# A change to a kernel

A Trainium2 kernel in raw Bass. Each change is traced through the code before it is run; then its result is given, and at the end why.

## The inputs

From the reference program:

~~~python
D_MODEL = 1024
BATCH = 1
SEQ = 512
DEPTH = 1
D_MIX = D_MODEL
GDN_HEADS = 4
GDN_DK = 128
GDN_DV = 128
GDN_QK = GDN_HEADS * GDN_DK
GDN_V = GDN_HEADS * GDN_DV
GDN_CONV = 4
GDN_CHUNK = 64
CF_CH = D_MIX - GDN_V
CF_KERNEL = 31
N_EXPERTS = 32
TOP_K = 4
D_FF = D_MODEL
SWIGLU_LIMIT = 7.0
SWIGLU_ALPHA = 1.702
MOE_BLOCK = 128
NORM_EPS = 1e-6
OFF_Q = 0
OFF_K = OFF_Q + GDN_QK
OFF_V = OFF_K + GDN_QK
OFF_Z = OFF_V + GDN_V
OFF_B = OFF_Z + GDN_V
OFF_A = OFF_B + GDN_HEADS
OFF_CF = OFF_A + GDN_HEADS
IN_COLS = OFF_CF + 2 * CF_CH
kernel_name = "hybrid_gdn_conformer_moe_block"
_drawn_inputs = setup_inputs
def setup_inputs(seed: int = 0) -> dict:
    key = jax.random.key(seed)
    ks = jax.random.split(key, 20)
    f32 = jnp.float32
    nrm = lambda k, shape, sc: jax.random.normal(k, shape, f32) * sc
    return {
        "x": jax.random.normal(ks[0], (BATCH, SEQ, D_MODEL), f32),
        "attn_norm_w": 1.0 + nrm(ks[1], (DEPTH, D_MODEL), 0.02),
        "w_in": nrm(ks[2], (DEPTH, D_MODEL, IN_COLS), D_MODEL ** -0.5),
        "gdn_conv_w": nrm(ks[3], (DEPTH, GDN_CONV, 2 * GDN_QK + GDN_V), GDN_CONV ** -0.5),
        "gdn_a_log": jnp.log(jax.random.uniform(ks[4], (DEPTH, GDN_HEADS), f32, 1.0, 16.0)),
        "gdn_dt_bias": nrm(ks[5], (DEPTH, GDN_HEADS), 0.1),
        "gdn_norm_w": 1.0 + nrm(ks[6], (DEPTH, GDN_DV), 0.02),
        "cf_dw_w": nrm(ks[7], (DEPTH, CF_KERNEL, CF_CH), CF_KERNEL ** -0.5),
        "cf_dw_b": nrm(ks[8], (DEPTH, CF_CH), 0.02),
        "cf_ln_w": 1.0 + nrm(ks[9], (DEPTH, CF_CH), 0.02),
        "cf_ln_b": nrm(ks[10], (DEPTH, CF_CH), 0.02),
        "w_out": nrm(ks[11], (DEPTH, D_MIX, D_MODEL), D_MIX ** -0.5),
        "ffn_norm_w": 1.0 + nrm(ks[12], (DEPTH, D_MODEL), 0.02),
        "w_router": nrm(ks[13], (DEPTH, D_MODEL, N_EXPERTS), D_MODEL ** -0.5),
        "b_router": nrm(ks[14], (DEPTH, N_EXPERTS), 0.01),
        "w_gate_up": nrm(ks[15], (DEPTH, N_EXPERTS, D_MODEL, 2 * D_FF), D_MODEL ** -0.5),
        "b_gate_up": nrm(ks[16], (DEPTH, N_EXPERTS, 2 * D_FF), 0.02),
        "w_down": nrm(ks[17], (DEPTH, N_EXPERTS, D_FF, D_MODEL), D_FF ** -0.5),
        "b_down": nrm(ks[18], (DEPTH, N_EXPERTS, D_MODEL), 0.02),
        "final_norm_w": 1.0 + nrm(ks[19], (D_MODEL,), 0.02),
    }
def setup_inputs(seed=0):
    import zlib
    import numpy as np
    out = dict(_drawn_inputs(seed))
    spreads = {}
    factors = {'gdn_dt_bias': 4.383, 'b_gate_up': 5.714, 'b_down': 6.606, 'final_norm_w': 2.831}
    for name, (base, spread) in spreads.items():
        noise = np.random.default_rng([zlib.crc32(name.encode()), seed]).standard_normal(out[name].shape)
        drawn = base * np.exp(spread * noise) if base else spread * noise
        out[name] = __import__('jax').numpy.asarray(drawn.astype(out[name].dtype))
    for name, factor in factors.items():
        out[name] = (out[name] * factor).astype(out[name].dtype)
    return out
~~~

## The kernel

This version passes the check below. Parts that the changes do not touch are left out, as marked.

~~~python
from contextlib import ExitStack
import concourse.bass as bass
from concourse import mybir
F32 = mybir.dt.float32
I32 = mybir.dt.int32
BF16 = mybir.dt.bfloat16
ALU = mybir.AluOpType
ACT = mybir.ActivationFunctionType
AX_X = mybir.AxisListType.X
P = 128
CHUNK = 64
TOP_K = 4
# ... lines 13 to 15 left out
GROUP = 32
GROUPS = 4
CAP = GROUP * GROUPS
STAGES = 4
def block_kernel(nc, x, attn_norm_w, w_in, gdn_conv_w, gdn_a_log, gdn_dt_bias, gdn_norm_w, cf_dw_w, cf_dw_b,
                 cf_ln_w, cf_ln_b, w_out, ffn_norm_w, w_router, b_router, w_gate_up, b_gate_up, w_down,
                 b_down, final_norm_w, out):
    _, SEQ, D = x.shape
# ... lines 24 to 29 left out
    E = w_router.shape[2]
    T = SEQ // P
    KC = D // P
    CT = CF // P
    TH = T * H
    HALF = D // 2
    QD = D // 4
# ... lines 37 to 40 left out
    SLOT = 2 * D
    NR_ROWS = SEQ
    PAST = 4 * SEQ
    ROUNDS_MAX = -(-SEQ // CAP)
# ... lines 45 to 49 left out
    with ExitStack() as ctx:
# ... lines 51 to 54 left out
        ring = sb("ring", 8 * SLOT)
        dslots = sb("dslots", 4 * SLOT)
        rows = sb("rows", T * D)
        hbuf = sb("hbuf", T * D)
        wq = sb("wq", 8 * 512)
# ... lines 60 to 66 left out
        ffnw = sb("ffnw", D)
# ... lines 68 to 70 left out
        idx = sb("idx", STAGES * GROUPS, I32)
        idx_in, idx_out = sb("idx_in", GROUPS, I32), sb("idx_out", GROUPS, I32)
# ... lines 73 to 77 left out
        def view(t, start, *dims):
            n = 1
            for d in dims:
                n *= d
            v = t[:, start:start + n]
            names = "abcd"[:len(dims)]
            if len(dims) > 1:
                v = v.rearrange(f"p ({' '.join(names)}) -> p {' '.join(names)}",
                                **{names[i]: dims[i] for i in range(1, len(dims))})
            return v
        xr = view(rows, 0, T, D)
# ... lines 89 to 91 left out
        x2 = view(hbuf, 0, T, D)
        wqT = view(wq, 0, H, 2 * T, P)
        bgu_rows = wq[0:E, 0:2 * D]
# ... lines 95 to 100 left out
        assert o0 <= 4 * SLOT
        xn = view(convbuf, 0, 2, D)
        thbuf = convbuf[:, 2 * (SEQ + CONV - 1):]
        o0 = 2 * D
# ... lines 105 to 109 left out
        xnT = [view(qkbuf, D * i, KC, P) for i in range(2)]
# ... lines 111 to 119 left out
        lmask = {s: consts[:, (8 + i) * P:(9 + i) * P] for i, s in enumerate(LEVELS)}
# ... lines 121 to 140 left out
        dtb, nA, bro = take(H), take(H), take(E)
        thb, beta, betah, ya, ym, ye, yl, gg = (take(T, H) for _ in range(8))
        gc, eg, ge, kts = (take(T, H) for _ in range(4))
        gtB = take(2, TH)
        rso, rsl = take(H), take(H)
        ss2, rstd2 = take(T), take(T)
        lg = take(E)
        m8, e4, pr4, sums = take(8), take(TOP_K), take(TOP_K), take(2)
        lgd, hits = take(E), take(E)
        pos = take(T, E)
        slot_gate = take(STAGES, GROUPS)
        rnd = take(8)
        rowf = take(GROUPS)
        fold = take(2 * H)
        leftf, cnt = take(E), take(E)
        assert off[0] <= 1600, off[0]
        Gm = view(kbg, 0, T, E)
        Gr = view(kbg, 2 * T * E + 8, T, E)
        Msk = kbg[:, T * E:T * E + T * E // 2].bitcast(BF16).rearrange("p (t e) -> p t e", t=T)
        i8 = kbg[:, 2 * T * E:2 * T * E + 8]
        S = view(sqbuf, 0, H, P)
        vn = view(sqbuf, SEQ, H, P)
        osb = [view(dslots, CT * (SEQ + PAD) + CT * SEQ + i * SEQ, H, P) for i in range(2)]
        osq = view(dslots, CT * (SEQ + PAD) + CT * SEQ + 2 * SEQ, H, P)
        mixT = [view(dslots, CT * (SEQ + PAD) + CT * SEQ + (3 + i) * SEQ, H, P) for i in range(2)]
        normrow = view(dslots, CT * (SEQ + PAD) + CT * SEQ + 5 * SEQ, P)
        router = take(KC, E)
        assert off[0] <= 2048, off[0]
        lgT = vbuf[:, 0:P]
        GT = vbuf[0:E, :]
        bdn = intra[0:E, 0:D]
        ab_sb = thbuf[:, 0:SEQ]
        prow = qkbuf[0:52, 0:CF]
        xg = view(wq, 0, GROUPS, QD)
        xT = view(wq, CAP * 8, GROUPS, KC * GROUP)
        hidT = view(wq, CAP * 16, GROUPS, 2, KC * GROUP)
        sg = view(zrows, 0, GROUPS, KC * GROUP)
        u2 = view(zrows, CAP * 8, GROUPS, KC * GROUP)
# ... lines 179 to 184 stand in the diff
        xn_dram = nc.dram_tensor("xn_rows", [NR_ROWS, D], F32, kind="Internal").ap()
        acc_dram = nc.dram_tensor("acc_rows", [NR_ROWS, D], F32, kind="Internal").ap()
        xn_q = xn_dram.rearrange("r (j n) -> (r j) n", j=4)
        acc_q = acc_dram.rearrange("r (j n) -> (r j) n", j=4)
        x_in = [sem(f"x_in{t}") for t in range(T)]
        xres_in = [sem(f"xres_in{t}") for t in range(T)]
        slot_in = [sem(f"slot_in{i}") for i in range(12)]
        param_in, gate_in, bias_in, late_in, wr_in = (sem(n) for n in
                                                      ("param_in", "gate_in", "bias_in", "late_in", "wr_in"))
        fin_in = [sem(f"fin_in{t}") for t in range(T)]
        acc_out, last_out = sem("acc_out"), sem("last_out")
        xn_out = [sem(f"xn_out{i}") for i in range(2)]
        act_self, dve_self, pool_self = sem("act_self"), sem("dve_self"), sem("pool_self")
        consts_ready, masks_ready = sem("consts_ready"), sem("masks_ready")
        params_turned, params_ready, bias_turned, bias_ready = (sem(n) for n in (
            "params_turned", "params_ready", "bias_turned", "bias_ready"))
        rstdx_ready, xs_ready, x_turned, h_act, h_dve = (sem(n) for n in (
            "rstdx_ready", "xs_ready", "x_turned", "h_act", "h_dve"))
        ab_done, ab_copied, ab_turned, g_ready, gsum_done, gc_ready = (sem(n) for n in (
            "ab_done", "ab_copied", "ab_turned", "g_ready", "gsum_done", "gc_ready"))
        cnt_read = sem("cnt_read")
        ab_dve, ab_act, ga_ready, fold_ready = sem("ab_dve"), sem("ab_act"), sem("ga_ready"), sem("fold_ready")
        proj_done, proj_act, proj_dve = (sem(n) for n in ("proj_done", "proj_act", "proj_dve"))
        conv_ready, tanh_ready, silu_ready, sq_ready = (sem(n) for n in (
            "conv_ready", "tanh_ready", "silu_ready", "sq_ready"))
        ssum_done, rs_ready, norm_ready = sem("ssum_done"), sem("rs_ready"), sem("norm_ready")
        gcb_done, kk_done, qk_done, kv_turned = (sem(n) for n in ("gcb_done", "kk_done", "qk_done", "kv_turned"))
        diff_ready, dec_ready, dmask_ready, egb_ready = (sem(n) for n in (
            "diff_ready", "dec_ready", "dmask_ready", "egb_ready"))
        a_ready, in_ready, kv_ready, qd_ready = (sem(n) for n in ("a_ready", "in_ready", "kv_ready", "qd_ready"))
        p_done, p_ready, xx_done, xx_ready = (sem(n) for n in ("p_done", "p_ready", "xx_done", "xx_ready"))
        uw_done, uw_ready = sem("uw_done"), sem("uw_ready")
        cacc_ready, mean_done, xc_ready, csq_ready, var_done, crs_ready, cy_ready, cth_ready, cmix_ready = (
            sem(n) for n in ("cacc_ready", "mean_done", "xc_ready", "csq_ready", "var_done", "crs_ready",
                             "cy_ready", "cth_ready", "cmix_ready"))
        ws_done, vn_ready, su_done, s_ready, o_done, o_copied = (sem(n) for n in (
            "ws_done", "vn_ready", "su_done", "s_ready", "o_done", "o_copied"))
        osq_ready, oss_ready, ors_ready, mix_ready, mix_turned, mixT_ready = (sem(n) for n in (
# ... lines 223 to 230 left out
        hot_ready, idx_done, idx_ready, gathered, xt_ready = (sem(n) for n in (
            "hot_ready", "idx_done", "idx_ready", "gathered", "xt_ready"))
        gu_used, hid_ready, g2_ready, sg_ready, act_ready = (sem(n) for n in (
            "gu_used", "hid_ready", "g2_ready", "sg_ready", "act_ready"))
        d_used, y_ready, scattered, y_last = sem("d_used"), sem("y_ready"), sem("scattered"), sem("y_last")
        d_last = [sem(f"d_last{g}") for g in range(GROUPS)]
        fss_ready, fin_ready, pool_step, landed = (sem(n) for n in ("fss_ready", "fin_ready", "pool_step",
                                                                    "landed"))
# ... lines 239 to 266 left out
        LAST_ORDER = (0, 2, 3, 1)
# ... lines 268 to 275 left out
        def unit_ap(u):
            return view(ring, (u % 8) * SLOT, KC, 256) if u < NU - 2 else view(ring, (u % 8) * SLOT, 4, 512)
        def tokens_left(engine, i):
            return engine.value_load(left[0:1, bass.ds(i, 1)], min_val=0, max_val=SEQ)
# ... lines 280 to 287 left out
        def _(sp):
            sp.dma_start(xr[:, 0, :], x2d[0:P, :]).then_inc(x_in[0], 16)
            for i, v in enumerate((cf_dw_b, cf_ln_w, cf_ln_b)):
# ... lines 291 to 296 left out
            for u in range(NU):
# ... lines 298 to 304 left out
                sp.dma_start(unit_ap(u), src).then_inc(slot_in[u % 8], 16)
            for i in range(4):
                sp.wait_ge(proj_done, LAST_TILE[4 + i] + 1)
                sp.dma_start(view(ring, (4 + i) * SLOT, 2, D), wout[:, 2 * i:2 * i + 2, :]).then_inc(
                    slot_in[4 + i], 16)
            def gate_up(i, c):
                e = i % E
                src = w_gate_up[0, e].rearrange("(p c) n -> p c n", c=KC)[:, c, :]
                sp.dma_start(view(ring, c * SLOT, SLOT), src).then_inc(slot_in[c], 16)
            def down_rows(e, u):
                return w_down[0, e].rearrange("(p c) n -> p c n", c=KC)[:, 2 * u:2 * u + 2, :]
            def down(i, u):
                e = i % E
                sp.dma_start(view(dslots, u * SLOT, 2, D), down_rows(e, u)).then_inc(slot_in[8 + u], 16)
# ... lines 319 to 327 left out
            for u in range(4):
                if u == 2:
                    sp.wait_ge(gathered, 16 * GROUPS)
# ... lines 331 to 336 left out
            with sp.Fori(2, m + 2) as i:
# ... lines 338 to 343 left out
            for u in range(4):
                sp.wait_ge(gu_used, m * KC + (KC + 2 * u + 2))
                sp.dma_start(view(ring, u * SLOT, 2, D), down_rows(E - 1, u)).then_inc(slot_in[u], 16)
            sp.wait_ge(scattered, m * (16 * GROUPS) + 32 * GROUPS)
# ... lines 348 to 355 left out
        def _(pool):
# ... lines 357 to 393 left out
            own.mark(nc.gpsimd.iota(thr, pattern=[[CAP, ROUNDS_MAX - 1]], base=CAP, channel_multiplier=0,
# ... lines 395 to 397 left out
            own.mark(nc.gpsimd.iota(view(slot_no, 0, GROUPS, 4, GROUP),
                                    pattern=[[GROUP, GROUPS], [0, 4], [1, GROUP]], base=1, channel_multiplier=0,
                                    allow_small_or_imprecise_dtypes=True))
            for j in range(4):
                a = GROUP * j
                own.settle()
                own.mark(nc.gpsimd.memset(past[a:a + GROUP, :], float(PAST + j)))
# ... lines 405 to 427 left out
            pool.wait_ge(xc_ready, CT)
            for j in range(CT):
                nc.gpsimd.tensor_tensor(ubuf[:, j, 0:SEQ], cacc[:, j, :], cacc[:, j, :], ALU.mult).then_inc(
                    csq_ready, 1)
            for t in range(T):
                pool.wait_ge(o_copied, 2 * t + 2)
                if t >= 1:
                    pool.wait_ge(oss_ready, t)
                nc.gpsimd.tensor_tensor(osq, osb[t % 2], osb[t % 2], ALU.mult).then_inc(osq_ready, 1)
            tgv = view(tg, 0, T, E, 5)
            def split(t):
                g, r = Gm[:, t, :], Gr[:, t, :]
                part = lambda k: tgv[:, t, :, k:k + 1].rearrange("p e o -> p (e o)")
                pool.wait_ge(gm_ready, t + 1)
                own.mark(nc.gpsimd.tensor_copy(part(2), g))
                own.settle()
                own.mark(nc.gpsimd.tensor_tensor(r, g, part(2), ALU.subtract))
                own.settle()
                own.mark(nc.gpsimd.tensor_copy(part(3), r))
                own.settle()
                own.mark(nc.gpsimd.tensor_tensor(r, r, part(3), ALU.subtract))
                own.settle()
                nc.gpsimd.tensor_copy(part(4), r).then_inc(tg_ready, 1)
            for t in range(T):
                if t == T - 1:
                    split(t - 1)
                pool.wait_ge(xn_ready, t + 1)
                pool.dma_start(xn_dram[t * P:(t + 1) * P, :], xn[:, t % 2, :]).then_inc(xn_out[t % 2], 16)
                if 1 <= t < T - 1:
                    split(t - 1)
            split(T - 1)
            for i in range(2):
                pool.wait_ge(xn_out[i], 16 * T // 2)
            def fetch_rows(now, stage, copies):
                nc.gpsimd.tensor_copy(now[:, :], idx[:, bass.ds(stage * GROUPS, GROUPS)]).then_inc(rows_known, 1)
                pool.wait_ge(rows_known, copies)
                pool.sem_inc(pool_step, 1)
            def gather(g):
# ... lines 466 to 475 stand in the diff
            def full_or_idle(i, full, empty):
                tokens = tokens_left(pool, i)
                with pool.If(tokens > 2 * GROUP):
                    full(2)
                    with pool.If(tokens > 3 * GROUP):
                        full(3)
                    with pool.Else():
                        empty(3)
                with pool.Else():
                    empty(2)
                    empty(3)
            pool.wait_ge(idx_ready, 1)
            fetch_rows(idx_in, 0, 1)
            for g in range(GROUPS):
                gather(g)
            for t in range(T):
                pool.wait_ge(acc_ready, t + 1)
                pool.dma_start(acc_dram[t * P:(t + 1) * P, :], x2[:, t, :]).then_inc(acc_out, 16)
            pool.wait_ge(idx_ready, 2)
            pool.wait_ge(xt_ready, 1)
            fetch_rows(idx_in, 1, 2)
            for g in range(GROUPS):
                gather(g)
            pool.wait_ge(acc_out, 16 * T)
            pool.wait_ge(route_ready, 1)
            m = visits_less_two(pool)
            pool.sem_inc(landed, 1)
            pool.wait_ge(idx_ready, 3)
            pool.wait_ge(xt_ready, 2)
# ... lines 505 to 511 stand in the diff
                fetch_rows(idx_in, (i + 2) % STAGES, i * 2 + 2)
                for g in range(2):
                    gather(g)
                full_or_idle(i + 2, gather, lambda g: idle(g - 2, gathered))
                pool.wait_ge(y_ready, i + 1)
                pool.sem_inc(pool_step, 1)
                fetch_rows(idx_out, (i - 1) % STAGES, i * 2 + 3)
                for g in range(2):
                    scatter(g)
# ... lines 521 to 532 stand in the diff
            own = Own(act, act_self)
            A = nc.scalar.activation
            act.preload_act_table_set("natural_log_exp_and_others")
            act.dma_start(prow[0:TAPS, :], cf_dw_w[0]).then_inc(param_in, 16)
            act.dma_start(wab, win[:, :, OFF_BA:OFF_BA + 2 * H]).then_inc(gate_in, 16)
            act.dma_start(dtb, gdn_dt_bias[0:1, :].to_broadcast([P, H])).then_inc(gate_in, 16)
            act.dma_start(nA, gdn_a_log[0:1, :].to_broadcast([P, H])).then_inc(gate_in, 16)
            act.wait_ge(consts_ready, 1)
            for t in range(T):
                act.wait_ge(x_in[t], 16)
                own.mark(A(zrows[:, (t % 2) * D:(t % 2) * D + D], xr[:, t, :], ACT.Square,
                           accum_out=ssx[:, t:t + 1]))
                own.settle()
                own.mark(A(rstdx[:, t:t + 1], ssx[:, t:t + 1], ACT.Ln, bias=epst, scale=1.0 / D))
                own.settle()
                A(rstdx[:, t:t + 1], rstdx[:, t:t + 1], ACT.Exp, scale=-0.5).then_inc(rstdx_ready, 1)
            act.dma_start(bgu_rows, b_gate_up[0]).then_inc(bias_in, 16)
            act.dma_start(router, w_router[0].rearrange("(c p) e -> p c e", p=P)).then_inc(wr_in, 16)
            act.dma_start(bro, b_router[0:1, :].to_broadcast([P, E])).then_inc(wr_in, 16)
            act.dma_start(ffnw[:, :], ffn_norm_w[0:1, :].to_broadcast([P, D])).then_inc(wr_in, 16)
            act.wait_ge(params_ready, 1)
            for c in range(0, KC, 2):
                act.wait_ge(x_turned, c + 1)
                A(hT[:, c, :], bank[c][:, :], ACT.Copy, scale=PT[:, c % CT, 46 + c // CT:47 + c // CT]
                  ).then_inc(h_act, 1)
            act.wait_ge(ab_done, 1)
            A(ab_sb, bank[3][:, :], ACT.Copy).then_inc(ab_copied, 1)
            act.wait_ge(ab_turned, 1)
            act.wait_ge(gate_in, 48)
            act.wait_ge(ab_dve, 1)
            A(thb, view(bank[4], 0, T, 2 * H)[:, :, 0:H], ACT.Tanh, scale=0.5).then_inc(ab_act, 1)
            act.preload_act_table_set("natural_log_exp_and_others")
            own.mark(A(nA, nA, ACT.Exp))
            own.mark(A(ye, ya, ACT.Exp, scale=-1.0))
            own.settle()
            A(yl, ye, ACT.Ln, bias=one1).then_inc(ab_act, 1)
            act.wait_ge(gsum_done, 1)
            act.wait_ge(gc_ready, 1)
# ... lines 571 to 573 left out
            def tile_copy(s):
# ... lines 575 to 583 left out
                elif kind == "qkv":
# ... lines 585 to 588 left out
                    A(preb[i % 2][:, CONV - 1:], bank_of(s)[:, :], ACT.Copy).then_inc(proj_act, 1)
# ... lines 590 to 617 left out
            def gdn(h, k):
# ... lines 619 to 627 left out
                if k == GDN_STEPS - 1:
                    act.wait_ge(uw_done, h + 1)
                    A(uval[:, h, :, :], view(bank[3], 0, T, P), ACT.Copy).then_inc(uw_ready, 1)
                    w = view(bank[4], 0, T, 2, CHUNK)
                    d = wqT[:, h, :, :].rearrange("p (t f) c -> p t f c", f=2)
                    A(d[:, :, 0, 0:CHUNK], w[:, :, 0, :], ACT.Copy).then_inc(uw_ready, 1)
                    A(d[:, :, 1, CHUNK:P], w[:, :, 1, :], ACT.Copy).then_inc(uw_ready, 1)
            for s in range(NT + 1):
# ... lines 636 to 645 left out
                if s == 5:
                    act.wait_ge(bias_turned, 1)
                    A(bgu.rearrange("p a b -> p (a b)"), bank[5][:, :], ACT.Copy).then_inc(bias_ready, 1)
# ... lines 649 to 658 left out
            def o_copy(n):
# ... lines 660 to 664 left out
                A(osb[t % 2][b:b + CHUNK, :, :], view(bank[3 + n % 2], 0, H, P)[ob:ob + CHUNK, :, :],
                  ACT.Copy).then_inc(o_copied, 1)
# ... lines 667 to 673 left out
            def mixT_copy(t):
# ... lines 675 to 677 left out
                A(mixT[t % 2], view(bank[6], 0, H, P), ACT.Copy).then_inc(mixT_ready, 1)
            def x2_square(t):
                act.wait_ge(x2_ready, t + 1)
                own.mark(A(zrows[:, 0:D], x2[:, t, :], ACT.Square, accum_out=ss2[:, t:t + 1]))
                own.settle()
            def x2_rstd(t):
                own.mark(A(rstd2[:, t:t + 1], ss2[:, t:t + 1], ACT.Ln, bias=epst, scale=1.0 / D))
                own.settle()
                A(rstd2[:, t:t + 1], rstd2[:, t:t + 1], ACT.Exp, scale=-0.5).then_inc(rstd2_ready, 1)
            def xnT_copy(t):
# ... lines 688 to 690 left out
                ins = A(xnT[t % 2][:, 0:4, :], view(bank[3], 0, 4, P), ACT.Copy)
                if t < T - 1:
                    ins = A(xnT[t % 2][:, 4:8, :], view(bank[4], 0, 4, P), ACT.Copy)
                ins.then_inc(xnT_ready, 1)
            def lgT_copy(t):
# ... lines 696 to 698 left out
                A(lgT, bank[5][:, 0:P], ACT.Copy).then_inc(lgT_copied, 1)
# ... lines 700 to 725 left out
            x2_rstd(0)
            xnT_copy(0)
            x2_square(1)
            x2_rstd(1)
            mixT_copy(3)
            lgT_copy(0)
            x2_square(2)
            x2_rstd(2)
            xnT_copy(1)
            top_exp(0)
            lgT_copy(1)
            xnT_copy(2)
            top_exp(1)
            lgT_copy(2)
            top_exp(2)
            x2_square(3)
            xnT_copy(3)
            x2_rstd(3)
            lgT_copy(3)
            top_exp(3)
            act.wait_ge(gt_done, 1)
            A(GT, bank[7][0:E, :], ACT.Copy).then_inc(gt_copied, 1)
            act.wait_ge(route_ready, 1)
            m = visits_less_two(act)
            def results(stage):
                gates = slot_gate.rearrange("p s g -> p (s g)")
                for g in range(GROUPS):
                    ins = A(yb[:, g, :], bank[4 + g // 2][:, (g % 2) * QD:(g % 2 + 1) * QD], ACT.Copy,
                            scale=gates[:, bass.ds(stage * GROUPS + g, 1)])
                ins.then_inc(y_ready, 1)
            def sigmoid_gate(visit):
                act.wait_ge(g2_ready, visit)
                A(sg, g2, ACT.Sigmoid, scale=ALPHA).then_inc(sg_ready, 1)
            act.sem_inc(y_ready, 1)
            sigmoid_gate(1)
            with act.Fori(1, m + 2) as i:
                sigmoid_gate(i + 1)
# ... lines 763 to 772 stand in the diff
            act.preload_act_table_set("natural_log_exp_and_others")
            for t in range(T):
                act.wait_ge(fin_in[t], 16)
                A(zrows[:, (t % 2) * D:(t % 2 + 1) * D], fin[:, t, :], ACT.Square, accum_out=ssx[:, t:t + 1]
                  ).then_inc(fss_ready, 1)
                act.wait_ge(fss_ready, 3 * t + 1)
                A(ssx[:, t:t + 1], ssx[:, t:t + 1], ACT.Ln, bias=epst, scale=1.0 / D).then_inc(fss_ready, 1)
                act.wait_ge(fss_ready, 3 * t + 2)
                A(rstdx[:, t:t + 1], ssx[:, t:t + 1], ACT.Exp, scale=-0.5).then_inc(fss_ready, 1)
        @block.vector
        def _(dve):
            own = Own(dve, dve_self)
            V = nc.vector
            bcm = lambda m: m.rearrange("p (o c) -> p o c", o=1).to_broadcast([P, T, P])
            dve.wait_ge(consts_ready, 1)
            V.tensor_reduce(fold, ident.rearrange("p (j k) -> p k j", j=4)[:, 0:2 * H, :], AX_X, ALU.add
                            ).then_inc(fold_ready, 1)
            dve.wait_ge(params_turned, 1)
            own.mark(V.tensor_copy(PT[:, :, 0:50], view(bank[3], 0, CT, 64)[:, :, 0:50]))
            own.settle()
            own.mark(V.tensor_scalar(PT[:, :, 0:TAPS], PT[:, :, 0:TAPS], 0.5, None, ALU.mult))
            own.mark(V.tensor_scalar(PT[:, :, 32:34], PT[:, :, 32:34], 0.5, None, ALU.mult))
            own.settle()
            dve.sem_inc(params_ready, 1)
            for t in range(T):
                dve.wait_ge(rstdx_ready, t + 1)
                V.tensor_scalar(xr[:, t, :], xr[:, t, :], rstdx[:, t:t + 1], None, ALU.mult).then_inc(xs_ready, 1)
            for c in range(1, KC, 2):
                dve.wait_ge(x_turned, c + 1)
                V.tensor_scalar(hT[:, c, :], bank[c][:, :], PT[:, c % CT, 46 + c // CT:47 + c // CT], None,
                                ALU.mult).then_inc(h_dve, 1)
            dve.wait_ge(ab_turned, 1)
            dve.wait_ge(gate_in, 48)
            own.mark(V.tensor_tensor(ym, view(bank[4], 0, T, 2 * H)[:, :, H:2 * H],
                                     dtb.rearrange("p (o h) -> p o h", o=1).to_broadcast([P, T, H]), ALU.add))
            own.settle()
            V.scalar_tensor_tensor(out=ya, in0=ym, scalar=-1.0, in1=ym, op0=ALU.mult, op1=ALU.max
                                   ).then_inc(ab_dve, 1)
# ... lines 811 to 826 left out
            dve.sem_inc(gc_ready, 1)
# ... lines 828 to 835 left out
            def taps(n, j_max):
                for _ in range(n):
# ... lines 838 to 850 left out
                    if k == TAPS - 1:
                        own.settle()
                        dve.sem_inc(cacc_ready, 1)
# ... lines 854 to 895 left out
            def level(h, s):
                dve.wait_ge(p_done, 5 * h + LEVELS.index(s))
                V.tensor_tensor(Pm, view(bank[5], 0, T, P), bcm(lmask[s]), ALU.mult).then_inc(p_ready, 1)
            def level_x(h, s):
                k = LEVELS.index(s)
# ... lines 901 to 905 left out
            def gdn(h, k):
# ... lines 907 to 916 left out
                if k == 1:
# ... lines 918 to 926 left out
                    dve.sem_inc(qd_ready, 1)
# ... lines 928 to 946 left out
                if k == 3:
# ... lines 948 to 953 left out
                    dve.sem_inc(kv_ready, 1)
# ... lines 955 to 1045 left out
            def residual(t):
# ... lines 1047 to 1050 left out
                own.mark(V.tensor_tensor(x2[:, t, HALF:D], pair[1][:, :], x2[:, t, HALF:D], ALU.add))
                own.settle()
                dve.sem_inc(x2_ready, 1)
# ... lines 1054 to 1061 left out
            def route(t):
# ... lines 1063 to 1075 left out
                dve.sem_inc(mx_ready, 1)
# ... lines 1077 to 1115 left out
            for t in range(T):
                own.mark(V.memset(tgv[:, t * E:(t + 1) * E, 0:1], float(4 * t * P - PAST)))
# ... lines 1118 to 1122 left out
            dve.sem_inc(tg_ready, 1)
# ... lines 1124 to 1142 left out
            def hot(e):
                for t in range(T):
                    V.tensor_scalar(ohv[:, t, :], slot_no[:, :], pos[:, t, bass.ds(e, 1)], None,
                                    ALU.is_equal).then_inc(hot_ready, 1)
            def lower(e):
                V.tensor_scalar(pos[:, :, bass.ds(e, 1)], pos[:, :, bass.ds(e, 1)], float(-CAP), None,
                                ALU.add).then_inc(hot_ready, 1)
            def xt_turn(visit):
                dve.wait_ge(gathered, visit * (16 * GROUPS))
# ... lines 1152 to 1154 left out
            STEPS_IDX = 3
            def numbers(base, stage):
# ... lines 1157 to 1164 left out
                mk(V.tensor_reduce(gates[:, bass.ds(stage * GROUPS, GROUPS)], ps[:, :, 2:5], AX_X, ALU.add))
                dve.wait_ge(s, c)
                mk(V.tensor_scalar(idx[:, bass.ds(stage * GROUPS, GROUPS)], rowf, past, None, ALU.add))
                dve.wait_ge(s, c)
                dve.sem_inc(idx_ready, 1)
# ... lines 1170 to 1172 left out
            dve.sem_inc(cnt_read, 1)
# ... lines 1174 to 1176 left out
            numbers(own.n, 0)
# ... lines 1178 to 1185 left out
            for r in range(ROUNDS_MAX):
                own.settle()
                own.mark(V.tensor_scalar(leftf, cnt, float(-r * CAP), 0.0, ALU.add, ALU.max))
# ... lines 1189 to 1192 left out
            dve.sem_inc(route_ready, 1)
# ... lines 1194 to 1197 left out
            for t in range(T):
# ... lines 1199 to 1201 left out
                V.tensor_tensor(x2[:, t, HALF:D], pair[1][:, :], x2[:, t, HALF:D], ALU.add
                                ).then_inc(acc_ready, 1)
            dve.wait_ge(idx_done, 2)
            numbers(own.n, 1)
# ... lines 1206 to 1211 left out
            numbers(own.n, 2)
            own.n += STEPS_IDX
            hot(3)
            dve.wait_ge(hot_ready, 4 * T + 3)
            lower(3)
            def hid_turn(visit):
                dve.wait_ge(gu_used, visit * KC)
                for g in range(GROUPS):
                    V.transpose(hidT[:, g, :, :].rearrange("p h (c s) -> p h c s", c=KC),
                                bank[g][:, :].rearrange("p (h r c) -> p h c r", h=2, c=KC)).then_inc(hid_ready, 1)
            def act_part(e, visit, base):
                s = own.s
                c = base
                dve.wait_ge(hid_ready, visit * GROUPS)
                def biased(out, half):
                    bias = bgu[:, half * KC:(half + 1) * KC, bass.ds(e, 1)]
                    bias = bias.rearrange("p b o -> p (b o)").rearrange("p (b o) -> p b o", o=1)
                    for g in range(GROUPS):
                        V.tensor_tensor(out[:, g, :].rearrange("p (b s) -> p b s", b=KC),
                                        hidT[:, g, half, :].rearrange("p (b s) -> p b s", b=KC),
                                        bias.to_broadcast([P, KC, GROUP]), ALU.add).then_inc(s, 1)
                biased(g2, 0)
                c = c + GROUPS
                dve.wait_ge(s, c)
                V.tensor_scalar(g2, g2, LIMIT, None, ALU.min).then_inc(g2_ready, 1)
                biased(u2, 1)
                c = c + GROUPS
                dve.wait_ge(s, c)
                V.tensor_scalar(u2, u2, LIMIT, -LIMIT, ALU.min, ALU.max).then_inc(s, 1)
                c = c + 1
                dve.wait_ge(sg_ready, visit)
                V.tensor_tensor(g2, g2, sg, ALU.mult).then_inc(s, 1)
                c = c + 1
                dve.wait_ge(s, c)
                dve.wait_ge(d_used, visit * 4)
                flat = lambda v: v.rearrange("p g n -> p (g n)")
                V.scalar_tensor_tensor(out=flat(actT), in0=flat(u2), scalar=1.0, in1=flat(g2), op0=ALU.add,
                                       op1=ALU.mult).then_inc(act_ready, 1)
            STEPS_ACT = 2 * GROUPS + 2
            LOOP_OWN = STEPS_IDX + STEPS_ACT
            hid_turn(1)
# ... lines 1253 to 1259 stand in the diff
                numbers(base, (i + 2) % STAGES)
                e3 = (i + 3) % E
                hot(e3)
                dve.wait_ge(hot_ready, (i + 4) * (T + 1) - 1)
                lower(e3)
# ... lines 1265 to 1270 stand in the diff
                V.scalar_tensor_tensor(out=fin[:, t, :], in0=fin[:, t, :], scalar=rstdx[:, t:t + 1], in1=finw,
                                       op0=ALU.mult, op1=ALU.mult).then_inc(fin_ready, 1)
        @block.tensor
        def _(pe):
            M = nc.tensor.matmul
            TR = nc.tensor.transpose
            pe.wait_ge(consts_ready, 1)
            pe.wait_ge(param_in, 112)
            for j in range(CT):
                ins = TR(view(bank[3], 0, CT, 64)[:, j, 0:50], prow[0:50, j * P:(j + 1) * P], ident[0:50, 0:50])
            ins.then_inc(params_turned, 1)
            for t in range(T):
                pe.wait_ge(xs_ready, t + 1)
                if t == 0:
                    pe.wait_ge(params_ready, 1)
                for c in range(KC):
                    ins = TR(bank[c][:, t * P:(t + 1) * P], xr[:, t, c * P:(c + 1) * P], ident)
                    if t == T - 1:
                        ins.then_inc(x_turned, 1)
            pe.wait_ge(h_act, KC // 2)
            pe.wait_ge(h_dve, KC // 2)
            pe.wait_ge(gate_in, 48)
            for r in range(2):
                for j in range(4):
                    c = 4 * r + j
                    ins = M(bank[3][GROUP * j:GROUP * j + 2 * H, :], wab[:, c, :], hT[:, c, :], start=(r == 0),
                            stop=(r == 1), skip_group_check=True)
            ins.then_inc(ab_done, 1)
            def bias_turn():
                pe.wait_ge(bias_in, 16)
                for j in range(2 * KC):
                    cols = bgu_rows.rearrange("e (h p c) -> e h c p", h=2, c=KC)[:, j // KC, j % KC, :]
                    ins = TR(view(bank[5], 0, 2 * KC, E)[:, j, :], cols, ident[0:E, 0:E])
                ins.then_inc(bias_turned, 1)
            def gates(k):
                if k == 0:
                    pe.wait_ge(ab_copied, 1)
                    pe.wait_ge(fold_ready, 1)
# ... lines 1309 to 1332 left out
            def proj(s, c):
# ... lines 1334 to 1336 left out
                if kind == "z":
                    u = NU - 2 + c // 4
                    pe.wait_ge(slot_in[u % 8], 32)
                    ins = M(bank_of(s)[:, :], hT[:, c, a * P:(a + 1) * P], unit_ap(u)[:, c % 4, :],
                            start=(c == 0), stop=(c == KC - 1))
                else:
                    u, half = UNIT_OF[s]
                    pe.wait_ge(slot_in[u % 8], 16 * (u // 8 + 1))
# ... lines 1345 to 1420 left out
            for s in range(NT):
                h, steps = gdn_of(s)
                at = AT[steps[0]] if steps else ()
                for c in range(KC):
# ... lines 1425 to 1434 left out
                    for n, a in enumerate(at):
# ... lines 1436 to 1483 left out
            def outp(t, k0, k1):
                pair = PAIRS[t % 2]
                for k in range(k0, k1):
# ... lines 1487 to 1490 left out
                    if k == 0 and t == 0:
                        pe.wait_ge(cmix_ready, CT)
                        pe.wait_ge(crs_ready, 1)
                        for i in range(4):
                            pe.wait_ge(slot_in[4 + i], 32)
# ... lines 1496 to 1498 left out
                    w = view(ring, (4 + c // 2) * SLOT, 2, D)[:, c % 2, half * HALF:(half + 1) * HALF]
# ... lines 1500 to 1593 left out
            def idx_mm(e, hot_wait):
                pe.wait_ge(hot_ready, hot_wait)
                for g in range(GROUPS):
                    for t in range(T):
                        ins = M(bank[6][:, 5 * g:5 * g + 5], ohv[:, t, g, :],
                                tgv[:, t, bass.ds(e, 1), :].rearrange("p o c -> p (o c)"),
# ... lines 1600 to 1621 left out
            pe.sem_inc(d_used, 4)
            def gu_mm(c, g):
                w = view(ring, c * SLOT, 2, D)
                for j in range(4):
                    ins = M(bank[g][GROUP * j:GROUP * (j + 1), :], xT[:, g, c * GROUP:(c + 1) * GROUP],
                            w[:, :, j * QD:(j + 1) * QD], start=(c == 0), stop=(c == KC - 1))
                return ins
            def gate_up(i, first=False):
                tokens = tokens_left(pe, i)
                for c0 in range(0, KC, 2):
                    pe.wait_ge(slot_in[c0], i * 16 + 48)
                    pe.wait_ge(slot_in[c0 + 1], i * 16 + 48)
                    with pe.If(tokens > 2 * GROUP):
                        for c in (c0, c0 + 1):
                            gu_mm(c, 2)
                        with pe.If(tokens > 3 * GROUP):
# ... lines 1638 to 1646 left out
                    if first and c0 == 6:
                        pe.wait_ge(idx_ready, 2)
                        idx_mm(2, 3 * T + 2)
                    if not first and c0 == 4:
                        pe.wait_ge(idx_ready, i + 2)
                        idx_mm((i + 2) % E, (i + 3) * (T + 1) - 1)
            def down_mm(u, g):
                w = view(dslots, u * SLOT, 2, D)
                for cc in range(2):
                    c = 2 * u + cc
                    for j in range(4):
                        b, col = bank[4 + g // 2], (g % 2) * QD
                        ins = M(b[GROUP * j:GROUP * (j + 1), col:col + QD],
                                actT[:, g, c * GROUP:(c + 1) * GROUP],
                                w[:, cc, j * QD:(j + 1) * QD],
                                start=(c == 0 and g % 2 == 0), stop=(c == KC - 1),
                                skip_group_check=True)
                return ins
            def down(i, tokens):
                for u in range(4):
                    pe.wait_ge(slot_in[8 + u], i * 16 + 16)
                    with pe.If(tokens > 2 * GROUP):
                        down_mm(u, 2)
                        with pe.If(tokens > 3 * GROUP):
                            down_mm(u, 3)
                    down_mm(u, 0)
                    down_mm(u, 1).then_inc(d_used, 1)
            pe.wait_ge(xt_ready, 1)
            pe.wait_ge(acc_ready, T)
            gate_up(0, first=True)
            with pe.Fori(1, m + 2) as i:
                pe.wait_ge(hid_ready, i * GROUPS)
                pe.wait_ge(xt_ready, i + 1)
                gate_up(i)
                pe.wait_ge(act_ready, i)
                pe.wait_ge(y_ready, i)
                tokens = tokens_left(pe, i - 1)
                down(i - 1, tokens)
# ... lines 1685 to 1711 stand in the diff
def kernel(**inputs):
    import numpy as _np
    import concourse.bacc as _bacc
    from concourse import mybir as _mybir
    from concourse.bass_utils import run_bass_kernel_spmd as _run
    nc = _bacc.Bacc("TRN2", target_bir_lowering=False, num_devices=1)
    arrays, args = {}, []
    for name in _INS:
        a = _np.ascontiguousarray(inputs[name])
        arrays[f"in_{name}_dram"] = a
        args.append(nc.dram_tensor(f"in_{name}_dram", a.shape, _mybir.dt.from_np(a.dtype), kind="ExternalInput").ap())
    shape = tuple(inputs['x'].shape)
    args.append(nc.dram_tensor("out_0_dram", shape, _mybir.dt.float32, kind="ExternalOutput").ap())
    block_kernel(nc, *args)
    r = _run(nc, [arrays], core_ids=[0])
    return r.results[0]["out_0_dram"]
~~~

## The check

Each version is built for the chip and then run in the instruction-level simulator with its race detector on. The run must end, and the outputs must be finite and agree with the reference within bounds. A version can fail by a data race, a semaphore race, a deadlock, NaN or inf, wrong values, a read of memory that it has not written, or a refusal by the build. The simulator fills memory that was never written with NaN and refuses most reads of bytes that still belong to an earlier tile. The race detector takes semaphore waits and drains, with what follows from them, as order. Queue order serves between TensorE's matmuls and transposes, except in the row-tile case below; on another engine it does not order a compute instruction's write after an earlier compute instruction's read, whatever the distance. It also counts as data races, when nothing orders them, two engines on one PSUM bank and 32-partition quadrant, reads included; two matmuls from different row tiles of one tiling mode into one bank and quadrant; and two Pool instructions in which different Q7 cores both read or both write the same 16 partitions, the cores being counted from each operand's start partition. A wait on an engine's compute instruction covers its earlier compute instructions. Most reads of SBUF or PSUM bytes last written under another tensor's name are refused, padding included.

## Change 1, to the kernel above

~~~diff
--- before.py
+++ after.py
@@ -179,6 +179,7 @@
         g2 = view(intra, 0, GROUPS, KC * GROUP)
         actT = view(intra, CAP * 8, GROUPS, KC * GROUP)
         yb = view(rows, 0, GROUPS, QD)
+        y_end = view(wq, CAP * 16, GROUPS, QD)
         finw = rows[:, D:2 * D]
         fin = view(hbuf, 0, T, D)
         bank = [ctx.enter_context(nc.psum_tensor(f"bank{i}", [P, 512], F32)) for i in range(8)]
@@ -466,10 +467,10 @@
                 pool.indirect_dma_start(out=xg[:, g, :], out_offset=None, in_=xn_q,
                                         in_offset=bass.IndirectOffsetOnAxis(ap=idx_in[:, g:g + 1], axis=0),
                                         bounds_check=PAST - 1, oob_is_err=False).then_inc(gathered, 16)
-            def scatter(g):
+            def scatter(g, numbers=idx_out, y=yb):
                 pool.indirect_dma_start(out=acc_q,
-                                        out_offset=bass.IndirectOffsetOnAxis(ap=idx_out[:, g:g + 1], axis=0),
-                                        in_=yb[:, g, :], in_offset=None, bounds_check=PAST - 1,
+                                        out_offset=bass.IndirectOffsetOnAxis(ap=numbers[:, g:g + 1], axis=0),
+                                        in_=y[:, g, :], in_offset=None, bounds_check=PAST - 1,
                                         oob_is_err=False, compute_op=ALU.add).then_inc(scattered, 16)
             def idle(k, done):
                 pool.dma_start(spare[0:1, k * H:(k + 1) * H], gdn_dt_bias[0:1, :]).then_inc(done, 16)
@@ -505,7 +506,7 @@
             fetch_rows(idx_in, 2, 3)
             for g in range(GROUPS):
                 gather(g)
-            with pool.Fori(1, m + 2) as i:
+            with pool.Fori(1, m + 1) as i:
                 pool.wait_ge(idx_ready, i + 3)
                 pool.wait_ge(xt_ready, i + 2)
                 pool.sem_inc(pool_step, 1)
@@ -521,12 +522,24 @@
                 full_or_idle(i - 1, scatter, lambda g: idle(g, scattered))
                 pool.wait_ge(scattered, i * (16 * GROUPS))
                 pool.sem_inc(landed, 1)
-            fetch_rows(idx_out, (E - 1) % STAGES, m * 2 + 6)
-            for n, g in enumerate(LAST_ORDER):
-                pool.wait_ge(y_last, n + 1)
+            fetch_rows(idx_out, (E - 2) % STAGES, m * 2 + 4)
+            pool.wait_ge(gathered, m * (16 * GROUPS) + 48 * GROUPS)
+            pool.sem_inc(pool_step, 1)
+            fetch_rows(idx_in, (E - 1) % STAGES, m * 2 + 5)
+            pool.wait_ge(y_ready, m + 2)
+            pool.sem_inc(pool_step, 1)
+            for g in range(2):
+                scatter(g)
+            full_or_idle(m, scatter, lambda g: idle(g, scattered))
+            def last_scatter(g):
+                pool.wait_ge(y_last, LAST_ORDER.index(g) + 1)
                 pool.sem_inc(pool_step, 1)
-                scatter(g)
-            pool.wait_ge(gathered, m * (16 * GROUPS) + 64 * GROUPS)
+                scatter(g, idx_in, y_end)
+            pool.wait_ge(scattered, m * (16 * GROUPS) + 16 * GROUPS)
+            pool.sem_inc(pool_step, 1)
+            last_scatter(0)
+            full_or_idle(m + 1, last_scatter, lambda g: idle(g, scattered))
+            last_scatter(1)
             pool.wait_ge(scattered, m * (16 * GROUPS) + 32 * GROUPS)
         @block.scalar
         def _(act):
@@ -763,10 +776,9 @@
                 act.wait_ge(d_used, i * 4 + 4)
                 act.wait_ge(landed, i)
                 results((i - 1) % STAGES)
-            act.wait_ge(landed, m + 2)
             for g in LAST_ORDER:
                 act.wait_ge(d_last[g], 1)
-                A(yb[:, g, :], bank[g][:, 0:QD], ACT.Copy,
+                A(y_end[:, g, :], bank[g][:, 0:QD], ACT.Copy,
                   scale=slot_gate[:, (E - 1) % STAGES, g:g + 1]).then_inc(y_last, 1)
             act.dma_start(finw, final_norm_w.rearrange("(o d) -> o d", o=1).to_broadcast([P, D])).then_inc(
                 late_in, 16)
@@ -1253,7 +1265,7 @@
             xt_turn(2)
             act_part(0, 1, own.n)
             own.n += STEPS_ACT
-            with dve.Fori(1, m + 2) as i:
+            with dve.Fori(1, m + 1) as i:
                 base = (i - 1) * LOOP_OWN + own.n
                 dve.wait_ge(idx_done, i + 3)
                 dve.wait_ge(rows_known, i * 2 + 1)
@@ -1265,6 +1277,8 @@
                 hid_turn(i + 1)
                 xt_turn(i + 2)
                 act_part(i % E, i + 1, base + STEPS_IDX)
+            hid_turn(m + 2)
+            act_part(E - 1, m + 2, m * LOOP_OWN + own.n)
             dve.wait_ge(late_in, 32)
             for t in range(T):
                 dve.wait_ge(fss_ready, 3 * t + 3)
@@ -1685,27 +1699,36 @@
             pe.wait_ge(act_ready, m + 2)
             pe.wait_ge(y_ready, m + 2)
             tokens = tokens_left(pe, m + 1)
-            for u in range(4):
-                pe.wait_ge(slot_in[u], m * 16 + 80)
-            def last_down(g):
-                for c in range(KC):
-                    w = view(ring, (c // 2) * SLOT, 2, D)[:, c % 2, :]
+            def last_down(u, g):
+                w = view(ring, u * SLOT, 2, D)
+                for cc in range(2):
+                    c = 2 * u + cc
                     for j in range(4):
                         ins = M(bank[g][GROUP * j:GROUP * (j + 1), 0:QD],
                                 actT[:, g, c * GROUP:(c + 1) * GROUP],
-                                w[:, j * QD:(j + 1) * QD], start=(c == 0), stop=(c == KC - 1))
-                ins.then_inc(d_last[g], 1)
-            last_down(0)
+                                w[:, cc, j * QD:(j + 1) * QD], start=(c == 0), stop=(c == KC - 1))
+                if u == 3:
+                    ins.then_inc(d_last[g], 1)
+            for u in range(3):
+                pe.wait_ge(slot_in[u], m * 16 + 80)
+                last_down(u, 0)
+                last_down(u, 1)
+                with pe.If(tokens > 2 * GROUP):
+                    last_down(u, 2)
+                    with pe.If(tokens > 3 * GROUP):
+                        last_down(u, 3)
+            pe.wait_ge(slot_in[3], m * 16 + 80)
+            last_down(3, 0)
             with pe.If(tokens > 2 * GROUP):
-                last_down(2)
+                last_down(3, 2)
                 with pe.If(tokens > 3 * GROUP):
-                    last_down(3)
+                    last_down(3, 3)
                 with pe.Else():
                     pe.sem_inc(d_last[3], 1)
             with pe.Else():
                 pe.sem_inc(d_last[2], 1)
                 pe.sem_inc(d_last[3], 1)
-            last_down(1)
+            last_down(3, 1)
 _INS = ['x', 'attn_norm_w', 'w_in', 'gdn_conv_w', 'gdn_a_log', 'gdn_dt_bias', 'gdn_norm_w', 'cf_dw_w', 'cf_dw_b',
         'cf_ln_w', 'cf_ln_b', 'w_out', 'ffn_norm_w', 'w_router', 'b_router', 'w_gate_up', 'b_gate_up', 'w_down',
         'b_down', 'final_norm_w']
~~~

### Trace

**Step 1, the hunks.**
- Names: `y_end = view(wq, CAP*16, GROUPS, QD)` is new.
- Pool: `scatter` takes `numbers` and `y`.
- Pool loop: `Fori(1, m+2)` becomes `Fori(1, m+1)`.
- Pool tail: the scatter of visit m and a conditional last scatter, reading `idx_in` and `y_end`. Touched: `gathered`, `scattered`, `y_ready`, `y_last`, `rows_known`, `pool_step`.
- ACT: `landed >= m+2` goes, and the last evacuation writes `y_end`.
- DVE: the loop is one trip shorter, followed by `hid_turn(m+2)` and `act_part(E-1, m+2, ...)`.
- PE: the last down projection runs by u, with groups interleaved over banks 0 to 3. It waits on `slot_in[u]` one at a time.

**Step 2, bytes of `y_end`.** CAP*16 = 2048 and GROUPS*QD = 1024, so it covers wq columns 2048 to 3071. `xg` is 0 to 1023 and `xT` is 1024 to 2047. `hidT` is 2048 to 4095, so `y_end` lies on its groups 0 and 1. Can ACT overwrite `hidT` while DVE reads it? Its last readers are the two `biased` passes of `act_part(E-1, m+2)`. The final `scalar_tensor_tensor` comes later and raises `act_ready` to m+2. PE waits `act_ready, m+2` before any `last_down` or `sem_inc(d_last...)`, and ACT waits `d_last[g]`. The order holds on both branches. The tensor name stays `wq`.

**Step 3, Pool counts.** Before the loop three visits are gathered: `gathered` = 192, `rows_known` = 3, `landed` = 1. Trip 1 fetches at copies 4 and 5, waits `scattered` 64, and makes `landed` 2. Trip m ends at `rows_known` 2m+3, `scattered` 64m, `landed` m+1, `gathered` 64m+192. The tail asks for copies 2m+4 and 2m+5, which match. `gathered, m*64 + 48*4` equals 64m+192, the exact total. The visit-m scatter, real or idle, brings `scattered` to 64m+64, which is waited for. The last visit brings 64m+128, the value SP also waits for.

**Step 4, index buffers.** Is `idx_in` overwritten while a gather reads it? The wait on the full `gathered` closes that. The previous scatters from `idx_out` landed at `wait_ge(scattered, i*64)` with i = m. The stage for visit m is (E-2)%4 = 2, and for visit m+1 it is 3. DVE's last `numbers`, at i = m, writes (m+2)%4 = 0, so both stages survive. Stage 3 was written at i = m-1 and is covered by Pool's wait `idx_ready, m+3`.

**Step 5, `yb` and visit m.** ACT trip m+1 waits `d_used` 4m+8 and `landed` m+1. The latter comes from Pool's trip m. It then writes `yb` and raises `y_ready` to 1+(m+1) = m+2. Pool waits exactly m+2 before `scatter`. Nothing writes `yb` again; `finw` is rows D to 2D, while `yb` is columns 0 to 1023. Removing `landed >= m+2` therefore leaves no buffer unguarded, since the last evacuation no longer goes to `yb`. `landed` now ends at m+1, and the printed waiters ask for no more.

**Step 6, accumulation in DRAM.** Both last visits add to `acc_q`, and a token can be in both experts. The Trainium skill's DMA page says an accumulate reads and later writes with nothing holding the bytes. `pool.wait_ge(scattered, m*64 + 64)` stands between visit m and `last_scatter(0)`. The idle writes to `spare` for k = 2 and 3 are separated by the same wait.

**Step 7, order of `y_last`.** LAST_ORDER is (0, 2, 3, 1), so the waits are 1, 2, 3, 4 for groups 0, 2, 3, 1. ACT increments in that order. With tokens at most 64, Pool skips waits 2 and 3, idles twice, then waits for 4. PE increments `d_last[2]` and `d_last[3]` in its Else, so ACT does not stall. Stale `y_end` groups are not scattered.

**Step 8, the shorter DVE loop against PE.** PE trip m+1 still runs `gate_up(m+1)` with `idx_ready, m+3` and `hot_ready >= (m+4)(T+1)-1`. DVE supplies idx_ready 3+m. Its trip-m `hot` reaches (m+4)T+m+3 = (m+4)(T+1)-1. Both are met. PE needs `xt_ready, m+2`, given by `xt_turn(m+2)` in DVE trip m; Pool asks at most m+2 too. The bank 6 result of that extra `idx_mm` has no reader or later printed writer, and the previous reader is behind `idx_ready`.

**Step 9, the peeled DVE part.** `hid_turn(m+2)` waits `gu_used` (m+2)*8, reached by visits 0 to m+1. In the loop, `act_part` starts at (i-1)*LOOP_OWN + own.n + STEPS_IDX. For i = m+1 without `numbers` the true count is m*LOOP_OWN + own.n, as written. Its own increments are 4+4+1+1 = 10 = STEPS_ACT. `sg_ready` m+2 comes from ACT trip m+1, and `d_used` (m+2)*4 equals 4 + 4(m+1).

**Step 10, waits lost with `numbers`.** Does `biased(g2, 0)` now overwrite `g2` under the previous visit's `scalar_tensor_tensor`, which only raises `act_ready`? The wait on `gu_used` does not cover it, since PE reaches `gate_up(m+1)` before `act_ready, m+1`. However, `act_part` begins with `dve.wait_ge(hid_ready, visit * GROUPS)`, met by DVE transposes issued after that instruction, so it is covered. `hid_turn` overwriting `hidT` is covered by the earlier `wait_ge(s, c)` after each `biased` pass. `actT` is guarded by `d_used`.

**Step 11, PE tail.** `slot_in[u]` stands at 16(m+1)+48 = 16m+64 for the last gate-up; the down load makes 16m+80. Each u waits before its slot's first read, and `view(ring, u*SLOT, 2, D)[:, cc]` is the old slice. c runs 0 to 7, with start at u = 0, cc = 0 and stop at u = 3. Interleaved groups use banks 0, 1, 2, 3, one each, with j in separate quadrants, so no `start` clears another group's bits. Does ACT's read of bank 0 meet PE writes there? After `last_down(3, 0)` PE writes only banks 2, 3, 1. The nested `If` conditions are constant, so groups 2 and 3 run for all u or for none. Earlier DVE reads of these banks precede `act_ready`.

**Step 12, stage and expert constants.** `E-1` as the last expert agrees with SP's `down_rows(E - 1, u)` load and with the existing `(E-1) % STAGES` gate. The body of `visits_less_two` is left out; these unchanged lines already rest on the same assumption.

**Step 13, weighing.** No fault was found. The riskiest new access is ACT's write of `y_end` over `hidT`, closed by `pe.wait_ge(act_ready, m + 2)` before `d_last`. Next is the peeled write of `g2`, closed by the `hid_ready` wait. The forecast is a pass, with some doubt left for unseen lines.

Verdict before the run: it passes the check (chance of passing: 88 in 100).

### Result

The version passed the check. It also gave the right result on a Trainium2 chip.

## Why change 1 passed

A near version failed with a data race:

~~~text
RaceCondition: Single-core race (core 0)
READ(acc_rows) without proper synchronization with prior op WRITE(acc_rows) that updates scattered to 1936, but this READ only waited on scattered >= 1920. Both are SDMA packets (numbered per (queue, engine) ring, over the whole run, in the order their producers registered them): prior is packet #260 on SWDGE queue 0 (qPoolDynamic) engine 1; current is packet #264 on SWDGE queue 0 (qPoolDynamic) engine 0: different SDMA engines of one queue, and nothing but a waited semaphore orders packets across engines. Remedy: wait the earlier DMA's semaphore before issuing the later one, or keep every pac [cut]
[cut]
~~~

From that version to this one:

~~~diff
--- before.py
+++ after.py
@@ -536,4 +536,6 @@
                 pool.sem_inc(pool_step, 1)
                 scatter(g, idx_in, y_end)
+            pool.wait_ge(scattered, m * (16 * GROUPS) + 16 * GROUPS)
+            pool.sem_inc(pool_step, 1)
             last_scatter(0)
             full_or_idle(m + 1, last_scatter, lambda g: idle(g, scattered))
~~~

The riskiest place is the Pool tail. Visit m is scattered from `yb`, and the last visit from `y_end`. Both add into `acc_q`, and one token may belong to both experts. Separate source buffers do nothing for that shared destination.

The rule is on the Trainium skill's DMA page: an accumulate reads its destination and writes it later, nothing holds the bytes between, and the same engine or queue does not order a DMA that reads what an earlier DMA wrote. The line that keeps it right is `pool.wait_ge(scattered, m * (16 * GROUPS) + 16 * GROUPS)` before `last_scatter(0)`.

The near version lacks that wait and its `pool_step` increment. Its READ of `acc_rows` had waited only for 1920, which is 64m with m = 30, the loop's last `pool.wait_ge(scattered, i * (16 * GROUPS))`. The WRITE brings `scattered` to 1936, one scatter further, so it is visit m's `scatter(0)`. The reader is likely `last_scatter(0)`; the message names packets on two SDMA engines, not instructions. The added wait asks for 1984, all four scatters or idles of visit m. On a chip the missing wait could lose an addend (not run).

The trace in hindsight. The forecast was right. Step 6 decided it: it named the read-then-write accumulate, the token shared by two experts, and the wait of 64m+64 between the visits. The near version's message confirms that hazard. With m = 30 the counts of step 3 become 1920 after the loop, 1984 after visit m and 2048 at the end, and the tail's `gathered` total is 2112. Step 12 rested on the left-out body of `visits_less_two`; the message's 1920 fits m = 30, hence 32 visits for 32 experts. Step 8's claim that bank 6 has no later reader rests on printed lines only. The passing run settles both for the simulator, and the chip run gave the right result.

To carry over. When a change gives the last of several accumulating scatters its own source and index buffers, check that a wait for the previous scatter's full semaphore count still precedes it, because both add into the same DRAM rows.
